# A change to a kernel

A Trainium2 kernel in Tile for eight cores. Each change is traced through the code before it is run; then its result is given, and at the end why.

## The inputs

From the reference program:

~~~python
D_MODEL = 1024
BATCH = 1
SEQ = 256
DEPTH = 2
CHUNK = 64
N_HEADS = 16
N_KV_HEADS = 4
HEAD_DIM = 64
WINDOW = 128
WINDOW_CHUNKS = WINDOW // CHUNK
BAND = WINDOW_CHUNKS * CHUNK
CONV_DIM = 512
CONV_WIDTH = 31
D_FF = 2816
N_EXPERTS = 8
TOP_K = 2
D_FF_EXPERT = 3584
ALPHA = (2.0 * DEPTH) ** 0.25
BETA = (8.0 * DEPTH) ** -0.25
LN_EPS = 1e-5
Q_DIM = N_HEADS * HEAD_DIM
KV_DIM = N_KV_HEADS * HEAD_DIM
IN_DIM = Q_DIM + 2 * KV_DIM + 2 * CONV_DIM + 2 * D_MODEL
N_DENSE = (DEPTH + 1) // 2
N_MOE = DEPTH // 2
MASK_VALUE = -1e30
kernel_name = "hybrid_conformer_swa_sink_moe_trunk"
~~~

The reference program's inputs, by name, type and shape, before any split over the cores:

~~~text
x: bfloat16 [1, 256, 1024]
c: bfloat16 [1, 1024]
w_ada: bfloat16 [2, 1024, 6144]
b_ada: bfloat16 [2, 6144]
w_in: bfloat16 [2, 1024, 4608]
conv_dw_w: bfloat16 [2, 31, 512]
conv_dw_b: bfloat16 [2, 512]
conv_ln_g: bfloat16 [2, 512]
conv_ln_b: bfloat16 [2, 512]
w_conv_out: bfloat16 [2, 512, 1024]
w_attn_out: bfloat16 [2, 1024, 1024]
attn_sinks: bfloat16 [2, 16]
w_o: bfloat16 [2, 1024, 1024]
post_ln_g: bfloat16 [2, 2, 1024]
post_ln_b: bfloat16 [2, 2, 1024]
ffn_w1: bfloat16 [1, 1024, 2816]
ffn_w3: bfloat16 [1, 1024, 2816]
ffn_w2: bfloat16 [1, 2816, 1024]
moe_router: bfloat16 [1, 1024, 8]
moe_w1: bfloat16 [1, 8, 1024, 3584]
moe_w3: bfloat16 [1, 8, 1024, 3584]
moe_w2: bfloat16 [1, 8, 3584, 1024]
~~~

## The kernel

This version passes the check below. Parts that the changes do not touch are left out, as marked.

~~~python
import numpy as np
import concourse.bass as bass
from concourse import mybir
BF = mybir.dt.bfloat16
F32 = mybir.dt.float32
ALU = mybir.AluOpType
ACTF = mybir.ActivationFunctionType
AX = mybir.AxisListType
ALL = [list(range(8))]
W8 = ("core_a", "core_b", "hbm")
ALPHA = 4.0 ** 0.25
EPS = 1e-5
PLAN = (1500, 1900, 0, 500, 700, 1800, 300, 300, 0, 1000, 3000, 1800, 700, 900, 0)
def input_shard_spec():
    return {
        "conv_dw_w": (None, None, W8),
        "conv_dw_b": (None, W8),
        "w_conv_out": (None, None, W8),
        "w_attn_out": (None, None, W8),
        "attn_sinks": (None, W8),
        "w_o": (None, None, W8),
        "ffn_w1": (None, None, W8),
        "ffn_w3": (None, None, W8),
        "ffn_w2": (None, None, W8),
        "moe_w1": (None, None, None, W8),
        "moe_w3": (None, None, None, W8),
        "moe_w2": (None, None, W8, None),
    }
# ... lines 29 to 41 left out
def kernel(tc, ins, outs):
    nc = tc.nc
    V, S, G, T, SP = nc.vector, nc.scalar, nc.gpsimd, nc.tensor, nc.sync
# ... lines 45 to 50 left out
    def ag(dst, src, pat, kind="repeat", **sizes):
        with tc.collective(replica_groups=ALL, shared_outs=[dst], sems=1) as cc:
            (s,) = cc.sems
            kw = {kind: pat}
            if sizes:
                kw["sizes"] = sizes
            n = cc.remote_dma_broadcast_einops(dst, src, remote_sem=s, **kw)
            cc.wait_inc(s, n, acquire=[dst])
    from contextlib import ExitStack
    ET = mybir.EngineType
    with ExitStack() as es:
        es.enter_context(tc.manual_schedule(engines={ET.PE, ET.Activation, ET.DVE, ET.Pool, ET.SP}))
        P = es.enter_context(tc.tile_pool(name="persist", bufs=1))
        PS = es.enter_context(tc.tile_pool(name="ps", bufs=1, space=bass.MemoryType.PSUM))
        def psum(shape, dt=F32, tag="mm", bufs=5):
            return PS.tile(shape, dt, tag=tag, bufs=bufs, name="ps_" + tag)
        def psum2(shape, dt=F32):
            return PS.tile(shape, dt, tag="aux", bufs=3, name="ps_aux")
        class Block:
            def __init__(self, dsts):
                self.cm = tc.collective(replica_groups=ALL, shared_outs=dsts, sems=len(dsts))
                self.cc = self.cm.__enter__()
                self.free = list(self.cc.sems)
            def send(self, dst, src, pat, kind="repeat", **sizes):
                s = self.free.pop(0)
                kw = {kind: pat}
                if sizes:
                    kw["sizes"] = sizes
                n = self.cc.remote_dma_broadcast_einops(dst, src, remote_sem=s, **kw)
                self.cc.wait_inc(s, n, acquire=[dst])
            def close(self):
                self.cm.__exit__(None, None, None)
        Wm = es.enter_context(tc.tile_pool(name="wmoe", bufs=1))
        w13 = [Wm.tile([128, 7168], BF, name=f"w13_{e}", tag=f"w13_{e}") for e in range(4)]
        Lw = es.enter_context(tc.tile_pool(name="l1w", bufs=1))
        X = es.enter_context(tc.tile_pool(name="xbuf", bufs=1))
        early_cm = tc.tile_pool(name="early", bufs=1)
        E = early_cm.__enter__()
        todo = []
        chain = []
        LIMIT = 1280 * 1024
        DATA = mybir.DependencyInfo(mybir.DependencyClass.Sync, mybir.DependencyReason.DATA)
        def wload(out, in_):
            n = 2
            for d_ in out.shape:
                n *= d_
            todo.append((out, in_, n))
        def burst(kb, after=None):
            left = kb * 1024
            while todo and left > 0:
                out, in_, n = todo.pop(0)
                left -= n
                d = SP.dma_start(out=out, in_=in_)
                if after is not None:
                    tc.add_manual_dep(d.ins, after.ins.name, DATA)
                tot = n
                for pd, pn in reversed(chain):
                    tot += pn
                    if tot > LIMIT:
                        tc.add_manual_dep(d.ins, pd.ins.name, DATA)
                        break
                chain.append((d, n))
        ev = {}
        plan = list(PLAN)
        def gate(inst):
            burst(plan.pop(0), inst)
        ones = P.tile([128, 128], BF, name="ones")
        V.memset(ones[:], 1.0)
        wide = P.tile([128, 512], BF, name="wide")
        V.memset(wide[:], 1.0)
        wada0t = E.tile([128, 8, 768], BF, name="wada0", tag="wada")
        wada0 = wada0t[:, :, 0:256]
        wada0b = wada0t[:, :, 256:768]
        vr = P.tile([88, 128], BF, name="vr")
        nudge = P.tile([1, 2], F32, name="nudge")
# ... lines 126 to 128 left out
        identf = P.tile([128, 128], F32, name="identf")
        SP.dma_start(out=identf[:], in_=ident_d[:, :])
        bada = P.tile([1, 2, 768], BF, name="bada")
# ... lines 132 to 134 left out
        def load_rest():
            S.dma_start(out=vr[8:40, :], in_=ins["post_ln_g"][:, :, :].rearrange("l i (k p) -> (l i k) p", p=128))
            S.dma_start(out=vr[40:72, :], in_=ins["post_ln_b"][:, :, :].rearrange("l i (k p) -> (l i k) p", p=128))
            S.dma_start(out=vr[72:80, :], in_=ins["conv_ln_g"][:, :].rearrange("l (k p) -> (l k) p", p=128))
            S.dma_start(out=vr[80:88, :], in_=ins["conv_ln_b"][:, :].rearrange("l (k p) -> (l k) p", p=128))
        xtok = E.tile([128, 2, 1024], BF, name="xtok")
        for i in range(2):
            wload(xtok[:, i, :], ins["x"][0, i * 128:(i + 1) * 128, :])
        def load_win(pool, l):
            w = pool.tile([128, 6144], BF, name=f"win{l}", tag=f"win{l}")[:, 0:5632].rearrange("p (k c) -> p k c", k=8)
            kv = (pid // 2) * 64
            segs = [(0, 64, pid * 64 + 1536), (64, 64, pid * 64 + 2048), (128, 128, pid * 128),
                    (256, 64, kv + 1024), (384, 64, kv + 1280),
                    (448, 128, pid * 128 + 2560), (576, 128, pid * 128 + 3584)]
            for off, n, src in segs:
                wload(w[:, :, off:off + n], ins["w_in"][l, :, bass.ds(src, n)].rearrange("(k p) c -> p k c", p=128))
            return w
        def load_small(pool, l, dma):
            d = {}
            d["dw"] = pool.tile([32, 2, 64], BF, name=f"dw{l}")
            V.memset(d["dw"][:], 0.0)
            dma(out=d["dw"][0:31, 0, :], in_=ins["conv_dw_w"][l, :, :])
            d["dwb"] = pool.tile([1, 64], BF, name=f"dwb{l}")
            dma(out=d["dwb"][:], in_=ins["conv_dw_b"][l:l + 1, :])
            d["sink"] = pool.tile([128, 1], BF, name=f"sink{l}")
            for h in range(2):
                dma(out=d["sink"][h * 64:(h + 1) * 64, :], in_=ins["attn_sinks"][l:l + 1, h:h + 1].to_broadcast([64, 1]))
            return d
        def load_outw(pool, l):
            d = {}
            ow = pool.tile([128, 2560], BF, name=f"ow{l}", tag=f"ow{l}")[:].rearrange("p (k c) -> p k c", c=128)
            d["wco"], d["wao"], d["wo"] = ow[:, 0:4, :], ow[:, 4:12, :], ow[:, 12:20, :]
            wload(d["wco"], ins["w_conv_out"][l, :, :].rearrange("(k p) c -> p k c", p=128))
            wload(d["wao"], ins["w_attn_out"][l, :, :].rearrange("(p k) c -> p k c", k=8))
            wload(d["wo"], ins["w_o"][l, :, :].rearrange("(p k) c -> p k c", k=8))
            return d
# ... lines 171 to 173 left out
        biast = P.tile([128, 2, 128], F32, name="biast")
# ... lines 175 to 180 left out
        fw1 = E.tile([128, 8, 352], BF, name="fw1")
        fw3 = E.tile([128, 8, 352], BF, name="fw3")
# ... lines 183 to 185 left out
        FM = (128, 128, 96)
        fw2 = []
        fw2src = ins["ffn_w2"][0, :, :].rearrange("(r f) c -> f r c", r=8)
        t01 = E.tile([128, 8, 2, 128], BF, name="fw201")
        wload(t01[:], ins["ffn_w2"][0, :, :].rearrange("(r f) c -> r f c", r=8)[:, 0:256, :].rearrange("r (f j) c -> f r (j c)", j=2).rearrange("f r (j c) -> f r j c", j=2))
        t2 = E.tile([128, 8, 128], BF, name="fw22")
# ... lines 192 to 194 left out
        ownrow = P.tile([128, 2, 3, 128], BF, name="ownrow")
        for a_, nm_ in enumerate(("post_ln_g", "post_ln_b")):
            wload(ownrow[:, a_, :, :], ins[nm_][:, :, bass.ds(pid * 128, 128)].rearrange("l i c -> (l i) c")[0:3, :].unsqueeze(0).to_broadcast([128, 3, 128]))
        ident = P.tile([128, 128], BF, name="ident")
        V.tensor_copy(ident[:], identf[:])
        onesf = P.tile([128, 128], F32, name="onesf")
        V.memset(onesf[:], 1.0)
        mhalf = P.tile([128, 2], F32, name="mhalf")
        V.memset(mhalf[:], -0.5)
        junk = P.tile([128, 128], BF, name="junk")
        def warm(n):
            ps = psum2([128, 512])
            for _ in range(n):
                T.matmul(ps[:], lhsT=ones[:], rhs=wide[:], start=True, stop=True)
        warm(8)
        zps, qbds = [], []
        def zero_pads(l):
            zp = (E if l == 0 else Lw).tile([128, 288], BF, name=f"zp{l}")
            G.memset(zp[:], 0.0)
            zps.append(zp)
            qbd = (E if l == 0 else Lw).tile([128, 4, 128], BF, name=f"qbd{l}")
            G.memset(qbd[:], 0.0)
            qbds.append(qbd)
        cps = psum2([128, 8], BF)
        T.transpose(cps[:, 0:8], vr[0:8, :], ident[0:8, 0:8])
        cT = P.tile([128, 8], F32, name="cT")
        V.tensor_copy(cT[:], cps[:, 0:8])
        ct = P.tile([128, 8], F32, name="ct")
        S.activation(ct[:], cT[:], ACTF.Tanh, scale=0.5)
        ch = P.tile([128, 8], F32, name="ch")
        V.tensor_scalar(ch[:], cT[:], 0.5, None, ALU.mult)
        cact = P.tile([128, 8], BF, name="cact")
        V.scalar_tensor_tensor(cact[:], ct[:], 1.0, ch[:], ALU.add, ALU.mult)
        def mod_tile(n, name):
            return P.tile([128, 8, n], F32, name=name)
        load_rest()
        def ada(blk, full, wt, l, boff, n, name):
            ps = psum2([128, 8])
            for j in range(n):
                for k in range(8):
                    T.matmul(ps[:, j:j + 1], lhsT=wt[:, k, j * 128:(j + 1) * 128], rhs=cact[:, k:k + 1], start=(k == 0), stop=False)
                T.matmul(ps[:, j:j + 1], lhsT=bada[0:1, l, boff + j * 128:boff + (j + 1) * 128], rhs=ones[0:1, 0:1], start=False, stop=True)
            own = P.tile([128, n], F32, name=name + "own")
            gate(V.tensor_copy(own[:], ps[:, 0:n]))
            blk.send(full[:], own[:], "R p f -> S p R f")
            return full[:].rearrange("p r j -> p (r j)").rearrange("p (a k) -> p a k", k=8)
        L_cm = tc.tile_pool(name="l0mix", bufs=1, reuse_waits="tile")
        L = L_cm.__enter__()
        def mixer_bufs(pool, l):
            return (pool.tile([128, 8, 68], F32, name=f"za{l}"), pool.tile([128, 8, 256], BF, name=f"atg{l}"),
                    pool.tile([128, 8, 256], BF, name=f"mga{l}"))
        mod0t, mod0bt = mod_tile(2, "mod0"), mod_tile(4, "mod0b")
        bufs0 = mixer_bufs(L, 0)
        xa0 = X.tile([128, 8, 132], F32, name="xa0", tag="xa")
        blk = Block([t[:] for t in (mod0t, mod0bt) + bufs0 + (xa0,)])
        mod0 = ada(blk, mod0t, wada0, 0, 0, 2, "mod0")
        def prep_layer(pool, l, sm):
            d = {}
            V.tensor_copy(sm["dw"][:, 1, :], sm["dw"][:, 0, :])
            ps = psum2([128, 32], BF)
            T.transpose(ps[:, 0:32], sm["dw"][:].rearrange("p h c -> p (h c)"), ident[0:32, 0:32])
            taps = pool.tile([128, 16, 2], F32, name=f"taps{l}")
            V.tensor_scalar(taps[:].rearrange("p a b -> p (a b)"), ps[:, 0:32], 0.5, None, ALU.mult)
            diag = pool.tile([128, 16, 64], BF, name=f"diag{l}")
            for h in range(2):
                sl = slice(h * 64, h * 64 + 64)
                G.tensor_tensor(diag[sl], ident[sl, sl].unsqueeze(1).to_broadcast([64, 16, 64]),
                                taps[sl, :, h:h + 1].to_broadcast([64, 16, 64]), ALU.mult)
            d["diag"] = diag
            d["dwb"] = sm["dwb"]
            f = pool.tile([128, 1], F32, name=f"sinkf{l}")
            V.tensor_copy(f[:], sm["sink"][:])
            d["sink"] = f
            return d
        zero_pads(0)
        pr0 = prep_layer(E, 0, sm0)
        xT = E.tile([128, 8, 256], BF, name="xT")
        for kk in range(4):
# ... lines 273 to 277 left out
            if kk % 2 == 0:
                V.tensor_copy(xT[:, 2 * kk:2 * kk + 2, :], tp[:, :, :])
            else:
                S.activation(xT[:, 2 * kk:2 * kk + 2, :], tp[:, :, :], ACTF.Copy)
        vps = psum2([128, 88], BF)
        T.transpose(vps[:, 0:88], vr[:], ident[0:88, 0:88])
        warm(3)
        vecs = P.tile([128, 88], F32, name="vecs")
        V.tensor_copy(vecs[:], vps[:, 0:88])
        axt0 = P.tile([128, 2, 128], F32, name="axt0")
        V.tensor_scalar(axt0[:], xtok[:, :, bass.ds(pid * 128, 128)], ALPHA, None, ALU.mult)
        def own_row(mod, part, sc, name):
            o = P.tile([128, 1], F32, name=name + "c")
            V.tensor_scalar(o[:], mod[:, part, bass.ds(pid, 1)], sc, None, ALU.mult)
            dg = P.tile([128, 128], F32, name=name + "d", tag="growd")
            V.tensor_scalar(dg[:], identf[:], o[:], None, ALU.mult)
            ps = psum2([128, 128])
            T.matmul(ps[:], lhsT=onesf[:], rhs=dg[:], start=True, stop=True)
            r = P.tile([128, 128], F32, name=name)
            V.tensor_copy(r[:], ps[:])
            return r
        def fold(mod, psc, psh, lnrow, name):
            Gt = P.tile([128, 8], F32, name=name + "G")
            Bt = P.tile([128, 8], F32, name=name + "B")
            g = vecs[:, 8 + lnrow * 8:16 + lnrow * 8]
            b = vecs[:, 40 + lnrow * 8:48 + lnrow * 8]
            o = P.tile([128, 8], F32, name=name + "o")
            V.tensor_scalar(o[:], mod[:, psc, :], 1.0, None, ALU.add)
            V.tensor_tensor(Gt[:], o[:], g, ALU.mult)
            V.tensor_tensor(Bt[:], o[:], b, ALU.mult)
            V.tensor_tensor(Bt[:], Bt[:], mod[:, psh, :], ALU.add)
            return Gt, Bt
        def stats(pool, parts, n, name):
            q = pool.tile([128, 4], F32, name=name + "q")
            ev["stats"] = V.tensor_reduce(q[:], parts.rearrange("p r f -> p f r"), AX.X, ALU.add)
            va = pool.tile([128, 2], F32, name=name + "va")
            V.scalar_tensor_tensor(va[:], q[:, 0:2], -1.0 / (n * n), q[:, 0:2], ALU.mult, ALU.mult)
            V.scalar_tensor_tensor(va[:], q[:, 2:4], EPS, va[:], ALU.add, ALU.add)
            s = pool.tile([128, 2], F32, name=name + "s")
            V.tensor_scalar(s[:], q[:, 0:2], 1.0 / n, None, ALU.mult)
            rstd = pool.tile([128, 2], F32, name=name + "r")
            G.tensor_tensor(rstd[:], va[:], mhalf[:], ALU.pow)
            nmr = pool.tile([128, 2], F32, name=name + "n")
            V.scalar_tensor_tensor(nmr[:], s[:, 0:2], -1.0, rstd[:], ALU.mult, ALU.mult)
            return s, rstd, nmr
        def xchg(blk, xa, pool, px, grow_, axt_, name):
            t = pool.tile([128, 2, 128], F32, name=name + "t", tag="xt32")
            pay = pool.tile([128, 132], F32, name=name + "pay", tag="pay")
            xv = pay[:, 0:128].bitcast(BF).rearrange("p (j c) -> p j c", j=2)
            for j in range(2):
                V.tensor_tensor(t[:, j, :], px[j][:], grow_[:], ALU.mult)
                V.scalar_tensor_tensor(xv[:, j, :], t[:, j, :], 1.0, axt_[:, j, :], ALU.mult, ALU.add, accum_out=pay[:, 128 + j:129 + j])
                g_ = S.activation(junk[:], xv[:, j, :], ACTF.Square, scale=1024 ** -0.5, accum_out=pay[:, 130 + j:131 + j])
            gate(g_)
            blk.send(xa[:], pay[:], "R p f -> S p R f")
            G.tensor_tensor(t[:], t[:], axt_[:], ALU.add)
            return t
        def residual(t, s, rstd, lnrow, name):
            o = P.tile([128, 2, 128], F32, name=name)
            for j in range(2):
                G.tensor_scalar(o[:, j, :], t[:, j, :], s[:, j:j + 1], rstd[:, j:j + 1], ALU.subtract, ALU.mult)
            G.tensor_tensor(o[:], o[:], ownrow[:, 0, lnrow:lnrow + 1, :].to_broadcast([128, 2, 128]), ALU.mult)
            G.tensor_tensor(o[:], o[:], ownrow[:, 1, lnrow:lnrow + 1, :].to_broadcast([128, 2, 128]), ALU.add)
            G.tensor_scalar(o[:], o[:], ALPHA, None, ALU.mult)
            return o
        def normed(pool, xa, s, rstd, nmr, name):
            xn = pool.tile([128, 2, 8, 128], BF, name=name + "xn", tag="xn")
            xj = [xa[:, :, j * 64:(j + 1) * 64].bitcast(BF) for j in range(2)]
            for hh in range(2):
                r = slice(4 * hh, 4 * hh + 4)
                V.tensor_scalar(xn[:, 0, r, :], xj[0][:, r, :], s[:, 0:1], rstd[:, 0:1], ALU.subtract, ALU.mult)
                if hh == 0:
                    S.activation(xn[:, 1, r, :], xj[1][:, r, :], ACTF.Identity, scale=rstd[:, 1:2], bias=nmr[:, 1:2])
                else:
                    V.tensor_scalar(xn[:, 1, r, :], xj[1][:, r, :], s[:, 1:2], rstd[:, 1:2], ALU.subtract, ALU.mult)
            return xn
        def to_channels(pool, xn, Gt, Bt, name):
            h = pool.tile([128, 8, 256], BF, name=name + "h", tag="h")
# ... lines 356 to 367 left out
        def mixer(blk, bufs, pool, l, h, win, pr, ow, mid=None, mid1=None, mid2=None):
            za, atg, mga = bufs
            def proj(c0):
                ps = psum([128, 256])
                for k in range(8):
                    T.matmul(ps[:], lhsT=win[:, k, c0:c0 + 128], rhs=h[:, k, :], start=(k == 0), stop=(k == 7))
                return ps
# ... lines 375 to 377 left out
            th = pool.tile([64, 256], BF, name=f"cvt{l}")
# ... lines 379 to 395 left out
            zpay = pool.tile([128, 68], F32, name=f"zpay{l}")
# ... lines 397 to 402 left out
            kT = pool.tile([128, 256], BF, name=f"kT{l}")
# ... lines 404 to 414 left out
            v2 = pool.tile([128, 3, 2, 64], BF, name=f"v2{l}")
            for d_ in range(2):
                S.activation(v2[:, :, d_, :], pv[:, :, :], ACTF.Copy)
            mx = pool.tile([128, 4], F32, name=f"mx{l}")
            sc = pool.tile([128, 4, 128], F32, name=f"sc{l}")
# ... lines 420 to 422 left out
            nm = pool.tile([128, 4], F32, name=f"nm{l}")
            sink = pr["sink"][:, 0:1]
            V.tensor_scalar(nm[:], mx[:], sink, -1.0, ALU.max, ALU.mult)
            den = pool.tile([128, 4], F32, name=f"den{l}")
            esk = pool.tile([128, 4], F32, name=f"esk{l}")
            pe = pool.tile([128, 4, 128], BF, name=f"pe{l}")
# ... lines 429 to 442 left out
            zn = pool.tile([128, 2, 8, 64], BF, name=f"zn{l}")
# ... lines 444 to 446 left out
            tg = pool.tile([128, 2, 256], F32, name=f"tg{l}")
            S.activation(tg[:, 0, :], psga[:], ACTF.Tanh, scale=0.5)
            S.activation(tg[:, 1, :], psgb[:], ACTF.Tanh, scale=0.5)
            pT = pool.tile([128, 4, 128], BF, name=f"pT{l}")
# ... lines 451 to 465 left out
            at = pool.tile([128, 4, 64], BF, name=f"at{l}")
# ... lines 467 to 471 left out
            zs = pool.tile([128, 4, 256], BF, name=f"zs{l}")
# ... lines 473 to 478 left out
            mg = pool.tile([128, 256], F32, name=f"mg{l}")
# ... lines 480 to 483 left out
            mg2 = pool.tile([128, 256], F32, name=f"mg2{l}")
            V.scalar_tensor_tensor(mg2[:], tg[:, 1, :], 1.0, pya[:], ALU.add, ALU.mult)
            mb = pool.tile([128, 256], BF, name=f"mb{l}")
# ... lines 487 to 491 left out
        def out_proj(l, ow, mga):
            px = [psum([128, 128]) for _ in range(2)]
            for j in range(2):
                for k in range(8):
                    T.matmul(px[j][:], lhsT=mga[:, k, j * 128:(j + 1) * 128], rhs=ow["wo"][:, k, :], start=(k == 0), stop=(k == 7))
            return px
        opsc = P.tile([128, 8], F32, name="opsc")
        V.tensor_scalar(opsc[:], mod0[:, 1, :], 1.0, None, ALU.add)
        hT = X.tile([128, 8, 256], BF, name="hT", tag="h")
        for k in range(8):
            if k % 3 == 2:
                S.activation(hT[:, k, :], xT[:, k, :], ACTF.Identity, scale=opsc[:, k:k + 1], bias=mod0[:, 0, k:k + 1])
            else:
                V.tensor_scalar(hT[:, k, :], xT[:, k, :], opsc[:, k:k + 1], mod0[:, 0, k:k + 1], ALU.mult, ALU.add)
        late = {}
        def mods0():
            late["mod0b"] = ada(blk, mod0bt, wada0b, 0, 256, 4, "mod0b")
            late["wada1"] = E.tile([128, 8, 768], BF, name="wada1", tag="wada")
            for i in range(4):
                wload(late["wada1"][:, 2 * i:2 * i + 2, :], ins["w_ada"][1, i * 256:(i + 1) * 256, bass.ds(pid * 768, 768)].rearrange("(k p) c -> p k c", p=128))
        mixer(blk, bufs0, L, 0, hT, win0, pr0, ow0, mods0)
        win1 = load_win(Lw, 1)
        ow1 = load_outw(Lw, 1)
        iota = P.tile([128, 512], F32, name="iota")
        wload(out=iota[:], in_=iota_d[:, :].to_broadcast([128, 512]))
        trif = P.tile([128, 128], F32, name="trif")
        wload(out=trif[:], in_=tri_d[:, :])
        pickf = P.tile([8, 16], F32, name="pickf")
        wload(out=pickf[:], in_=pick_d[:, :])
        rt = P.tile([128, 8, 8], BF, name="rt")
        wload(out=rt[:], in_=ins["moe_router"][0, :, :].rearrange("(k p) e -> p k e", p=128))
        rto = P.tile([128, 8], BF, name="rto")
        wload(out=rto[:], in_=ins["moe_router"][0, bass.ds(pid * 128, 128), :])
        def load_w13(t, e):
            v = t[:].rearrange("p (i k c) -> p i k c", i=2, k=8)
            for i, nm_ in enumerate(("moe_w1", "moe_w3")):
                for q in range(4):
                    wload(v[:, i, 2 * q:2 * q + 2, :], ins[nm_][0, e, q * 256:(q + 1) * 256, :].rearrange("(k p) c -> p k c", p=128))
        FO = (0, 128, 256, 320)
        def load_w2(t, e):
            v = t[:, 0:4096].rearrange("p (f c) -> p f c", f=4)
            for f in range(3):
                wload(v[:, f, :], ins["moe_w2"][0, e, FO[f]:FO[f] + 128, :])
            G.memset(v[0:64, 3, :], 0.0)
            wload(v[64:128, 3, :], ins["moe_w2"][0, e, 384:448, :])
        load_w13(w13[0], 0)
        load_w13(w13[1], 1)
        mga = bufs0[2]
        mod0b = late["mod0b"]
        g1r = own_row(mod0b, 0, 0.5, "g1r0")
        px = out_proj(0, ow0, mga)
        xa = xa0
        xt32 = xchg(blk, xa0, X, px, g1r, axt0, "x1")
        blk.close()
        warm(19)
        fG, fB = fold(mod0b, 2, 1, 0, "ffn")
        s_, r_, n_ = stats(X, xa[:, :, 128:132], 1024, "x1")
        xn = normed(X, xa, s_, r_, n_, "x1")
        hT = to_channels(X, xn, fG, fB, "x1")
        L_cm.__exit__(None, None, None)
        L_cm = tc.tile_pool(name="ffn", bufs=1, reuse_waits="tile")
        L = L_cm.__enter__()
        actg = [L.tile([128, 8, 256], BF, name=f"actg{j}") for j in range(3)]
        mod1t = mod_tile(6, "mod1")
        xa1 = X.tile([128, 8, 132], F32, name="xa1", tag="xa")
        blk = Block([actg[j][0:FM[j]] for j in range(3)] + [mod1t[:], xa1[:]])
        def fcols(w, k, j):
            return w[:, k, 256:352] if j == 2 else w[:, k, 0:256].rearrange("p (m two) -> p two m", two=2)[:, j, :]
        for j in range(3):
            M = FM[j]
# ... lines 562 to 567 left out
            sg_ = L.tile([128, 256], F32, name="fsg", tag="fsg", bufs=2)
            S.activation(sg_[0:M], pp[0][0:M, :], ACTF.Silu)
            ab = L.tile([128, 256], BF, name="fab", tag="fab", bufs=2)
            gate(V.tensor_tensor(ab[0:M], sg_[0:M], pp[1][0:M, :], ALU.mult))
            blk.send(actg[j][0:M], ab[0:M], "R p f -> S p R f")
            if j == 0:
                axt1 = residual(xt32, s_, r_, 0, "axt1")
                zero_pads(1)
        g2r = own_row(mod0b, 3, 1.0, "g2r0")
        pr1 = prep_layer(Lw, 1, sm1)
        S.activation(nudge[:, 0:1], nudge[:, 1:2], ACTF.Exp)
        mod1 = ada(blk, mod1t, late["wada1"], 1, 0, 6, "mod1")
        px = [psum([128, 128]) for _ in range(2)]
        for j in range(3):
            for t in range(2):
                for r in range(8):
                    T.matmul(px[t][:], lhsT=actg[j][0:FM[j], r, t * 128:(t + 1) * 128], rhs=fw2[j][0:FM[j], r, :],
                             start=(j == 0 and r == 0), stop=(j == 2 and r == 7))
        xa = xa1
        xt32 = xchg(blk, xa1, X, px, g2r, axt1, "x2")
        blk.close()
        L_cm.__exit__(None, None, None)
        warm(20)
        iG, iB = fold(mod1, 1, 0, 1, "inp")
        load_w13(w13[2], 2)
        s_, r_, n_ = stats(X, xa[:, :, 128:132], 1024, "x2")
        xn = normed(X, xa, s_, r_, n_, "x2")
        hT = to_channels(X, xn, iG, iB, "x2")
        early_cm.__exit__(None, None, None)
        Wb = es.enter_context(tc.tile_pool(name="wmoe2", bufs=1, reuse_waits="tile"))
        w13 += [Wb.tile([128, 7168], BF, name=f"w13_{e}", tag=f"w13_{e}") for e in range(4, 8)]
        w2 = [Wb.tile([128, 4096], BF, name=f"w2_{e}") for e in range(1)]
        load_w2(w2[0], 0)
        load_w13(w13[3], 3)
        gwo = P.tile([128, 8], F32, name="gwo")
        gbw = P.tile([128, 8, 16], F32, name="gbw")
        rST = P.tile([128, 16], F32, name="rST")
        iota1 = P.tile([128, 256], BF, name="iota1")
        tri = P.tile([128, 128], BF, name="tri")
        pick = P.tile([8, 16], BF, name="pick")
        axc = P.tile([128, 256], F32, name="axc")
        g1c = P.tile([128, 1], F32, name="g1c")
        def moe_prep1():
            late["g1r"] = own_row(mod1, 2, 0.5, "g1r1")
            hG, hB = fold(mod1, 4, 3, 2, "moe")
            late["h"] = hG, hB
            V.tensor_scalar(g1c[:], mod1[:, 2, bass.ds(pid, 1)], 0.5, None, ALU.mult)
            pax = psum2([128, 256])
            for j in range(2):
                T.transpose(pax[:, j * 128:(j + 1) * 128], axt2[:, j, :], identf[:])
            V.tensor_copy(axc[:], pax[:])
        def moe_prep2():
            hG, hB = late["h"]
            hGo = P.tile([128, 1], F32, name="hGo")
            V.tensor_copy(hGo[:], hG[:, bass.ds(pid, 1)])
            V.tensor_scalar(gwo[:], rto[:], hGo[:], None, ALU.mult)
            late["g2r"] = own_row(mod1, 5, 1.0, "g2r1")
            gbs = P.tile([128, 16], F32, name="gbs")
            V.tensor_tensor(gbw[:, :, 0:8], rt[:], hG[:].unsqueeze(2).to_broadcast([128, 8, 8]), ALU.mult)
            V.tensor_tensor(gbw[:, :, 8:16], rt[:], hB[:].unsqueeze(2).to_broadcast([128, 8, 8]), ALU.mult)
            V.tensor_reduce(gbs[:], gbw[:].rearrange("p k e -> p e k"), AX.X, ALU.add)
            pst = psum2([128, 16])
            T.matmul(pst[:, 0:16], lhsT=onesf[:], rhs=gbs[:], start=True, stop=True)
            V.tensor_copy(rST[:], pst[:, 0:16])
            V.tensor_copy(iota1[:], iota[:, 0:256])
            V.tensor_copy(tri[:], trif[:])
            V.tensor_copy(pick[:], pickf[:])
        L_cm = tc.tile_pool(name="l1mix", bufs=1, reuse_waits="tile")
        L = L_cm.__enter__()
        bufs1 = mixer_bufs(L, 1)
        mga = bufs1[2]
        xa2 = X.tile([128, 8, 132], F32, name="xa2", tag="xa")
        sa = P.tile([128, 8, 16], F32, name="sa3")
        blk = Block([t[:] for t in bufs1 + (xa2, sa)])
        axt2 = residual(xt32, s_, r_, 1, "axt2")
        mixer(blk, bufs1, L, 1, hT, win1, pr1, ow1, None, moe_prep1, moe_prep2)
        px = out_proj(1, ow1, mga)
        pxc = psum([128, 256])
        for k in range(8):
            T.matmul(pxc[:], lhsT=ow1["wo"][:, k, :], rhs=mga[:, k, :], start=(k == 0), stop=(k == 7))
        xa = xa2
        xt32 = xchg(blk, xa2, X, px, late["g1r"], axt2, "x3")
        xf = P.tile([128, 256], F32, name="xf3")
        V.scalar_tensor_tensor(xf[:], pxc[:], g1c[:], axc[:], ALU.mult, ALU.add)
        pl = psum2([128, 2, 8])
        for j in range(2):
            T.matmul(pl[:, j, :], lhsT=xf[:, j * 128:(j + 1) * 128], rhs=gwo[:], start=True, stop=True)
        so = P.tile([128, 16], F32, name="so3")
        ev["so"] = V.tensor_copy(so[:], pl[:, :, :].rearrange("p j e -> p (j e)"))
        warm(14)
        blk.send(sa[:], so[:], "R p f -> S p R f")
        blk.close()
        hG, hB = late["h"]
        g2row = late["g2r"]
        L_cm.__exit__(None, None, None)
        Mo = es.enter_context(tc.tile_pool(name="moe", bufs=1, reuse_waits="tile"))
        w2.append(Mo.tile([128, 4096], BF, name="w2_1"))
        load_w2(w2[1], 1)
        load_w13(w13[4], 4)
        ring = [psum([128, 2, 256]) for _ in range(5)]
        for i, t in enumerate(ring):
            if i < 2:
                V.memset(t[:], 0.0)
            else:
                S.activation(t[:], onesf[:].unsqueeze(1).to_broadcast([128, 4, 128]).rearrange("p a b -> p (a b)") if False else biast[:].rearrange("p v k -> p (v k)").unsqueeze(1).to_broadcast([128, 2, 256]), ACTF.Copy, scale=0.0)
        s4, rstd, nmr = stats(Mo, xa[:, :, 128:132], 1024, "m3")
        xn = X.tile([128, 2, 8, 128], BF, name="x3xn", tag="xn")
        for hh in range(2):
            r = slice(4 * hh, 4 * hh + 4)
            S.activation(xn[:, 1, r, :], xa[:, r, 64:128].bitcast(BF), ACTF.Identity, scale=rstd[:, 1:2], bias=nmr[:, 1:2])
        s20 = Mo.tile([128, 2, 8], F32, name="s20")
        V.tensor_reduce(s20[:].rearrange("p j c -> p (j c)"), sa[:].rearrange("p r f -> p f r"), AX.X, ALU.add)
        lg = Mo.tile([128, 2, 8], F32, name="lg")
        m8 = Mo.tile([128, 2, 8], F32, name="m8")
        burst(9999, ev["so"])
        for j in range(2):
            V.scalar_tensor_tensor(lg[:, j, :], s20[:, j, :], rstd[:, j:j + 1], rST[:, 8:16], ALU.mult, ALU.add)
            V.scalar_tensor_tensor(lg[:, j, :], rST[:, 0:8], nmr[:, j:j + 1], lg[:, j, :], ALU.mult, ALU.add)
        for j in range(2):
            V.max(m8[:, j, :], lg[:, j, :])
        mask = Mo.tile([128, 2, 8], BF, name="mask")
        V.tensor_tensor(mask[:], lg[:], m8[:, :, 1:2].to_broadcast([128, 2, 8]), ALU.is_ge)
        V.tensor_scalar(xn[:, 0, 0:4, :], xa[:, 0:4, 0:64].bitcast(BF), s4[:, 0:1], rstd[:, 0:1], ALU.subtract, ALU.mult)
        pc = psum2([8, 1])
        for j in range(2):
            T.matmul(pc[:, 0:1], lhsT=mask[:, j, :], rhs=ones[:, 0:1], start=(j == 0), stop=(j == 1))
        pr = psum2([128, 2, 8])
        T.matmul(pr[:, 0, :], lhsT=tri[:], rhs=mask[:, 0, :], start=True, stop=True)
        T.matmul(pr[:, 1, :], lhsT=ones[:], rhs=mask[:, 0, :], start=True, stop=False)
        T.matmul(pr[:, 1, :], lhsT=tri[:], rhs=mask[:, 1, :], start=False, stop=True)
        cb = Mo.tile([8, 128], BF, name="cb")
        V.tensor_copy(cb[:], pc[:, 0:1].to_broadcast([8, 128]))
        po = psum2([128, 16])
        T.matmul(po[:, 0:16], lhsT=cb[:], rhs=pick[:], start=True, stop=True)
        warm(4)
        rk1 = Mo.tile([128, 2, 8], F32, name="rk1")
        V.scalar_tensor_tensor(rk1[:], pr[:, :, :], 1.0, mask[:], ALU.add, ALU.mult)
        V.tensor_scalar(xn[:, 0, 4:8, :], xa[:, 4:8, 0:64].bitcast(BF), s4[:, 0:1], rstd[:, 0:1], ALU.subtract, ALU.mult)
        ni = Mo.tile([1, 16], mybir.dt.int32, name="ni")
        V.tensor_scalar(ni[:, 8:16], po[0:1, 8:16], 1.0, 256.0, ALU.max, ALU.min)
        V.tensor_scalar(ni[:, 0:7], po[0:1, 0:7], 512.0, None, ALU.min)
        V.tensor_scalar(ni[:, 7:8], po[0:1, 7:8], 256.0, 512.0, ALU.subtract, ALU.min)
        pog = Mo.tile([128, 8], F32, name="pog")
        V.tensor_copy(pog[:], po[:, 0:8])
# ... lines 712 to 718 left out
        def shapes(e):
            T.move_shape([sr[T][e]], [[(1, cnts[e])]])
            V.move_shape([sr[V][e]], [[(1, cnts[e])]])
            S.move_shape([sr[S][e]], [[(1, cnts[e])]])
            S.move_shape([sr2[e]], [[(1, cnts[e]), (256, 2)]])
        hms, acts, pes = {}, {}, {}
        turn = [0]
        def bank():
            turn[0] += 1
            return ring[turn[0] % 5]
        y = Lw.tile([128, 6144], BF, name="y", tag="win1")[:].rearrange("p (m s) -> p m s", m=8)
        sgs = [[Mo.tile([128, 2, 256], BF, name=f"sg{i}{fp}") for i in range(2)] for fp in range(2)]
        for t in sgs[0] + sgs[1]:
            G.memset(t[:], 0.0)
        def onehot(e):
            shapes(e)
            pe_ = Mo.tile([128, 2, 256], BF, name="pe", tag="pe", bufs=2)
            for j in range(2):
                V.tensor_scalar(pe_[:, j, :], iota1[:], rk1[:, j, e:e + 1], None, ALU.is_equal)
            pes[e] = pe_
        def gather(e, half):
            if half == 0:
                shapes(e)
                hms[e] = Mo.tile([128, 8, 256], BF, name="hm", tag="hm", bufs=2)
            hm = hms[e]
            pss = []
            for kk in (2 * half, 2 * half + 1):
# ... lines 746 to 750 left out
                pss.append(ps)
            for n_, kk in enumerate((2 * half, 2 * half + 1)):
                for i in range(2):
                    k = 2 * kk + i
                    ps = pss[n_]
                    if n_ == 0:
                        V.tensor_scalar(hm[:, k, :].shape_from_register(sr[V][e]), ps[:, i, :].shape_from_register(sr[V][e]),
                                        hG[:, k:k + 1], hB[:, k:k + 1], ALU.mult, ALU.add)
                    else:
                        S.activation(hm[:, k, :].shape_from_register(sr[S][e]), ps[:, i, :].shape_from_register(sr[S][e]),
                                     ACTF.Identity, scale=hG[:, k:k + 1], bias=hB[:, k:k + 1])
        def up(e, fp):
            if fp == 0:
                acts[e] = Mo.tile([128, 4, 256], BF, name="act", tag="act", bufs=2)
            act = acts[e]
            w = w13[e][:].rearrange("p (i k c) -> p i k c", i=2, k=8)
            pp = [bank(), bank()]
            for i in range(2):
                for f in range(2):
                    o_ = FO[2 * fp + f]
                    for k in range(8):
                        T.matmul(pp[i][:, f, :].shape_from_register(sr[T][e]), lhsT=w[:, i, k, o_:o_ + 128],
                                 rhs=hms[e][:, k, :].shape_from_register(sr[T][e]), start=(k == 0), stop=(k == 7))
            sg = sgs[fp][e % 2]
            if fp == 0:
                S.activation(sg[:].shape_from_register(sr2[e]), pp[0][:].shape_from_register(sr2[e]), ACTF.Silu)
            else:
                S.activation(sg[:, 0, :].shape_from_register(sr[S][e]), pp[0][:, 0, :].shape_from_register(sr[S][e]), ACTF.Silu)
                S.activation(sg[64:128, 1, :].shape_from_register(sr[S][e]), pp[0][64:128, 1, :].shape_from_register(sr[S][e]), ACTF.Silu)
            V.tensor_tensor(act[:, 2 * fp:2 * fp + 2, :], sg[:], pp[1][:], ALU.mult)
        def down(e):
            w = w2[e][:, 0:4096].rearrange("p (f c) -> p f c", f=4)
            for mp in range(4):
                ps = bank()
                for i in range(2):
                    m = 2 * mp + i
                    for f in range(4):
                        T.matmul(ps[:, i, :].shape_from_register(sr[T][e]), lhsT=w[:, f, m * 128:(m + 1) * 128],
                                 rhs=acts[e][:, f, :].shape_from_register(sr[T][e]), start=(f == 0), stop=(f == 3))
                if e < 7:
                    dst = y[:, 2 * mp:2 * mp + 2, bass.ds(offs[e], 256)]
                else:
                    dst = y[:, 2 * mp:2 * mp + 2, 256:768][:, :, bass.ds(off7[0], 256)]
                if mp % 2 == 0:
                    V.tensor_copy(dst, ps[:])
                else:
                    S.activation(dst, ps[:], ACTF.Copy)
        onehot(0)
        gather(0, 0)
# ... lines 800 to 805 left out
        sl = Mo.tile([128, 2, 8], F32, name="sl")
        G.tensor_tensor(sl[:], rk1[:], pog[:].unsqueeze(1).to_broadcast([128, 2, 8]), ALU.add)
        eq = Mo.tile([128, 2, 2, 8], F32, name="eq")
        V.tensor_tensor(eq[:, 0, :, :], lg[:], m8[:, :, 0:1].to_broadcast([128, 2, 8]), ALU.is_ge)
        G.tensor_tensor(eq[:, 1, :, :], mask[:], eq[:, 0, :, :], ALU.subtract)
        for a_ in range(2):
            G.tensor_tensor(eq[:, a_, :, :], eq[:, a_, :, :], sl[:], ALU.mult)
        slot = Mo.tile([128, 4], F32, name="slot")
        V.tensor_reduce(slot[:], eq[:].rearrange("p a j e -> p (a j) e"), AX.X, ALU.add)
        gate = Mo.tile([128, 2, 2], F32, name="gate")
        G.tensor_tensor(gate[:, 0, :].unsqueeze(2), m8[:, :, 0:1], m8[:, :, 1:2], ALU.subtract)
        S.activation(gate[:, 0, :], gate[:, 0, :], ACTF.Tanh, scale=0.5)
        G.tensor_scalar(gate[:, 1, :], gate[:, 0, :], -0.5, 0.5, ALU.mult, ALU.add)
        G.tensor_scalar(gate[:, 0, :], gate[:, 0, :], 0.5, 0.5, ALU.mult, ALU.add)
        ow_ = Lw.tile([128, 2560], BF, name="pgq", tag="ow1")
        pg = ow_[:, 0:1024].rearrange("p (j s) -> p j s", j=2)
        pg2 = Mo.tile([128, 512], BF, name="pg2")
        for j in range(2):
            G.tensor_scalar(pg[:, j, :], iota[:], slot[:, j:j + 1], gate[:, 0, j:j + 1], ALU.is_equal, ALU.mult)
            G.tensor_scalar(pg2[:], iota[:], slot[:, 2 + j:3 + j], gate[:, 1, j:j + 1], ALU.is_equal, ALU.mult)
            G.tensor_tensor(pg[:, j, :], pg[:, j, :], pg2[:], ALU.add)
        grow = X.tile([128, 2, 1024], BF, name="grow", tag="h")
        wload(grow[0:1, 0, :], ins["post_ln_g"][1, 1:2, :])
        wload(grow[0:1, 1, :], ins["post_ln_b"][1, 1:2, :])
        Q = ow_[:, 1024:2048].rearrange("p (t s) -> p t s", t=4)
        axt3 = residual(xt32, s4, rstd, 2, "axt3")
        for e in range(8):
            up(e, 0)
# ... lines 834 to 838 left out
            if e < 6:
                t = (Wm if e < 4 else Wb).tile([128, 7168], BF, name=f"w2_{e + 2}", tag=f"w13_{e}")
                load_w2(t, e + 2)
                if e < 3:
                    load_w13(w13[e + 5], e + 5)
                burst(9999)
                w2.append(t)
            if e < 6:
                onehot(e + 2)
            if e > 0:
                down(e - 1)
            if 2 <= e < 6:
                t = e - 2
                pw = psum2([128, 512])
                gs = slice((t % 2) * 512, (t % 2) * 512 + 512)
                T.matmul(pw[:], lhsT=ones[0:1, :], rhs=grow[0:1, t // 2, gs], start=True, stop=True)
                S.activation(grow[:, t // 2, gs], pw[:], ACTF.Copy)
                pq = psum2([128, 256], BF)
                for j in range(2):
                    T.transpose(pq[:, j * 128:(j + 1) * 128], pg[:, j, t * 128:(t + 1) * 128], ident[:])
                V.tensor_copy(Q[:, t, :], pq[:, 0:256])
        ya = Wb.tile([128, 7168], BF, name="ya", tag="w13_7")[:, 0:4096].rearrange("p (h r s) -> p h r s", h=2, r=8)
        xa = X.tile([128, 8, 132], F32, name="xaf", tag="xa")
        blk = Block([ya[:, 0], ya[:, 1], xa[:]])
        yS = ow_[:, 2048:2560].rearrange("p (t s) -> p t s", t=4)
        px = [psum([128, 128]) for _ in range(2)]
        def combine(h):
            psS = psum2([128, 2, 128])
            for i in range(2):
                for r in range(8):
                    T.matmul(psS[:, i, :], lhsT=ya[:, h, r, i * 128:(i + 1) * 128], rhs=ident[:], start=(r == 0), stop=(r == 7))
            V.tensor_tensor(yS[:, 2 * h:2 * h + 2, :], psS[:, :, :], g2row[:].unsqueeze(1).to_broadcast([128, 2, 128]), ALU.mult)
            for j in range(2):
                for i in range(2):
                    t = 2 * h + i
                    T.matmul(px[j][:], lhsT=Q[:, t, j * 128:(j + 1) * 128], rhs=yS[:, t, :], start=(t == 0), stop=(t == 3))
        blk.send(ya[:, 0], y[:, :, 0:256], "R p S f -> S p R f", kind="rearrange")
        down(7)
        warm(4)
        blk.send(ya[:, 1], y[:, :, 256:512], "R p S f -> S p R f", kind="rearrange")
        combine(0)
        warm(4)
        combine(1)
        pay = Mo.tile([128, 132], F32, name="pay")
        xv = pay[:, 0:128].bitcast(BF).rearrange("p (j c) -> p j c", j=2)
        for j in range(2):
            V.scalar_tensor_tensor(xv[:, j, :], px[j][:], 1.0, axt3[:, j, :], ALU.mult, ALU.add, accum_out=pay[:, 128 + j:129 + j])
            S.activation(junk[:], xv[:, j, :], ACTF.Square, scale=1024 ** -0.5, accum_out=pay[:, 130 + j:131 + j])
        blk.send(xa[:], pay[:], "R p f -> S p R f")
        blk.close()
        s4f, rstdf, nmrf = stats(Mo, xa[:, :, 128:132], 1024, "fin")
        ot = X.tile([128, 2, 1024], BF, name="ot", tag="xn")
        os_ = [ot[:, j, :] for j in range(2)]
        xj = [xa[:, :, j * 64:(j + 1) * 64].bitcast(BF) for j in range(2)]
        S.activation(os_[1].rearrange("p (r c) -> p r c", r=8), xj[1], ACTF.Identity, scale=rstdf[:, 1:2], bias=nmrf[:, 1:2])
        V.tensor_scalar(os_[0].rearrange("p (r c) -> p r c", r=8), xj[0], s4f[:, 0:1], rstdf[:, 0:1], ALU.subtract, ALU.mult)
        for j in range(2):
            V.tensor_tensor(os_[j], os_[j], grow[:, 0, :], ALU.mult)
# ... lines 897 to 899 left out
~~~

## The check

Each version is built for the chip and then run in the instruction-level simulator with its race detector on. The run must end, and the outputs must be finite and agree with the reference within bounds. A version can fail by a data race, a semaphore race, a deadlock, NaN or inf, wrong values, a read of memory that it has not written, or a refusal by the build. The simulator fills memory that was never written with NaN and refuses most reads of bytes that still belong to an earlier tile. Tile gives a tile its slot at its first write; tiles of one tag take their slots in the order in which the code first writes them, while other ready work may be reordered; a deadlock over slots is found when the kernel is built. The race detector takes semaphore waits and drains, with what follows from them, as order. Queue order serves between TensorE's matmuls and transposes, except in the row-tile case below; on another engine it does not order a compute instruction's write after an earlier compute instruction's read, whatever the distance. It also counts as data races, when nothing orders them, two engines on one PSUM bank and 32-partition quadrant, reads included; two matmuls from different row tiles of one tiling mode into one bank and quadrant; and two Pool instructions in which different Q7 cores both read or both write the same 16 partitions, the cores being counted from each operand's start partition. A wait on an engine's compute instruction covers its earlier compute instructions. Most reads of SBUF or PSUM bytes last written under another tensor's name are refused, padding included.

## Change 1, to the kernel above

~~~diff
--- before.py
+++ after.py
@@ -10,7 +10,7 @@
 W8 = ("core_a", "core_b", "hbm")
 ALPHA = 4.0 ** 0.25
 EPS = 1e-5
-PLAN = (1500, 1900, 0, 500, 700, 1800, 300, 300, 0, 1000, 3000, 1800, 700, 900, 0)
+PLAN = (1500, 2000, 0, 500, 600, 1900, 0, 0, 300, 3000, 0, 2000, 600, 800, 0)
 def input_shard_spec():
     return {
         "conv_dw_w": (None, None, W8),
@@ -307,7 +307,7 @@
             V.tensor_tensor(Bt[:], o[:], b, ALU.mult)
             V.tensor_tensor(Bt[:], Bt[:], mod[:, psh, :], ALU.add)
             return Gt, Bt
-        def stats(pool, parts, n, name):
+        def stats(pool, parts, n, name, between=None):
             q = pool.tile([128, 4], F32, name=name + "q")
             ev["stats"] = V.tensor_reduce(q[:], parts.rearrange("p r f -> p f r"), AX.X, ALU.add)
             va = pool.tile([128, 2], F32, name=name + "va")
@@ -317,6 +317,8 @@
             V.tensor_scalar(s[:], q[:, 0:2], 1.0 / n, None, ALU.mult)
             rstd = pool.tile([128, 2], F32, name=name + "r")
             G.tensor_tensor(rstd[:], va[:], mhalf[:], ALU.pow)
+            if between:
+                between(s, rstd)
             nmr = pool.tile([128, 2], F32, name=name + "n")
             V.scalar_tensor_tensor(nmr[:], s[:, 0:2], -1.0, rstd[:], ALU.mult, ALU.mult)
             return s, rstd, nmr
@@ -539,6 +541,7 @@
         mga = bufs0[2]
         mod0b = late["mod0b"]
         g1r = own_row(mod0b, 0, 0.5, "g1r0")
+        g2r = own_row(mod0b, 3, 1.0, "g2r0")
         px = out_proj(0, ow0, mga)
         xa = xa0
         xt32 = xchg(blk, xa0, X, px, g1r, axt0, "x1")
@@ -554,7 +557,7 @@
         actg = [L.tile([128, 8, 256], BF, name=f"actg{j}") for j in range(3)]
         mod1t = mod_tile(6, "mod1")
         xa1 = X.tile([128, 8, 132], F32, name="xa1", tag="xa")
-        blk = Block([actg[j][0:FM[j]] for j in range(3)] + [mod1t[:], xa1[:]])
+        blk = Block([actg[j][0:FM[j]] for j in range(3)] + [xa1[:], mod1t[:]])
         def fcols(w, k, j):
             return w[:, k, 256:352] if j == 2 else w[:, k, 0:256].rearrange("p (m two) -> p two m", two=2)[:, j, :]
         for j in range(3):
@@ -573,10 +576,8 @@
             if j == 0:
                 axt1 = residual(xt32, s_, r_, 0, "axt1")
                 zero_pads(1)
-        g2r = own_row(mod0b, 3, 1.0, "g2r0")
         pr1 = prep_layer(Lw, 1, sm1)
         S.activation(nudge[:, 0:1], nudge[:, 1:2], ACTF.Exp)
-        mod1 = ada(blk, mod1t, late["wada1"], 1, 0, 6, "mod1")
         px = [psum([128, 128]) for _ in range(2)]
         for j in range(3):
             for t in range(2):
@@ -585,6 +586,7 @@
                              start=(j == 0 and r == 0), stop=(j == 2 and r == 7))
         xa = xa1
         xt32 = xchg(blk, xa1, X, px, g2r, axt1, "x2")
+        mod1 = ada(blk, mod1t, late["wada1"], 1, 0, 6, "mod1")
         blk.close()
         L_cm.__exit__(None, None, None)
         warm(20)
@@ -602,6 +604,7 @@
         gwo = P.tile([128, 8], F32, name="gwo")
         gbw = P.tile([128, 8, 16], F32, name="gbw")
         rST = P.tile([128, 16], F32, name="rST")
+        gbs = P.tile([128, 16], F32, name="gbs")
         iota1 = P.tile([128, 256], BF, name="iota1")
         tri = P.tile([128, 128], BF, name="tri")
         pick = P.tile([8, 16], BF, name="pick")
@@ -621,17 +624,16 @@
             hGo = P.tile([128, 1], F32, name="hGo")
             V.tensor_copy(hGo[:], hG[:, bass.ds(pid, 1)])
             V.tensor_scalar(gwo[:], rto[:], hGo[:], None, ALU.mult)
-            late["g2r"] = own_row(mod1, 5, 1.0, "g2r1")
-            gbs = P.tile([128, 16], F32, name="gbs")
             V.tensor_tensor(gbw[:, :, 0:8], rt[:], hG[:].unsqueeze(2).to_broadcast([128, 8, 8]), ALU.mult)
             V.tensor_tensor(gbw[:, :, 8:16], rt[:], hB[:].unsqueeze(2).to_broadcast([128, 8, 8]), ALU.mult)
             V.tensor_reduce(gbs[:], gbw[:].rearrange("p k e -> p e k"), AX.X, ALU.add)
+            S.activation(iota1[:], iota[:, 0:256], ACTF.Copy)
+            S.activation(tri[:], trif[:], ACTF.Copy)
+            S.activation(pick[:], pickf[:], ACTF.Copy)
+        def moe_prep3():
             pst = psum2([128, 16])
             T.matmul(pst[:, 0:16], lhsT=onesf[:], rhs=gbs[:], start=True, stop=True)
-            V.tensor_copy(rST[:], pst[:, 0:16])
-            V.tensor_copy(iota1[:], iota[:, 0:256])
-            V.tensor_copy(tri[:], trif[:])
-            V.tensor_copy(pick[:], pickf[:])
+            S.activation(rST[:], pst[:, 0:16], ACTF.Copy)
         L_cm = tc.tile_pool(name="l1mix", bufs=1, reuse_waits="tile")
         L = L_cm.__enter__()
         bufs1 = mixer_bufs(L, 1)
@@ -649,40 +651,43 @@
         xt32 = xchg(blk, xa2, X, px, late["g1r"], axt2, "x3")
         xf = P.tile([128, 256], F32, name="xf3")
         V.scalar_tensor_tensor(xf[:], pxc[:], g1c[:], axc[:], ALU.mult, ALU.add)
+        warm(3)
         pl = psum2([128, 2, 8])
         for j in range(2):
             T.matmul(pl[:, j, :], lhsT=xf[:, j * 128:(j + 1) * 128], rhs=gwo[:], start=True, stop=True)
         so = P.tile([128, 16], F32, name="so3")
         ev["so"] = V.tensor_copy(so[:], pl[:, :, :].rearrange("p j e -> p (j e)"))
-        warm(14)
+        moe_prep3()
+        warm(11)
         blk.send(sa[:], so[:], "R p f -> S p R f")
         blk.close()
         hG, hB = late["h"]
-        g2row = late["g2r"]
         L_cm.__exit__(None, None, None)
         Mo = es.enter_context(tc.tile_pool(name="moe", bufs=1, reuse_waits="tile"))
         w2.append(Mo.tile([128, 4096], BF, name="w2_1"))
+        load_w13(w13[4], 4)
         load_w2(w2[1], 1)
-        load_w13(w13[4], 4)
+        load_w13(w13[5], 5)
         ring = [psum([128, 2, 256]) for _ in range(5)]
-        for i, t in enumerate(ring):
-            if i < 2:
-                V.memset(t[:], 0.0)
-            else:
-                S.activation(t[:], onesf[:].unsqueeze(1).to_broadcast([128, 4, 128]).rearrange("p a b -> p (a b)") if False else biast[:].rearrange("p v k -> p (v k)").unsqueeze(1).to_broadcast([128, 2, 256]), ACTF.Copy, scale=0.0)
-        s4, rstd, nmr = stats(Mo, xa[:, :, 128:132], 1024, "m3")
+        for t in ring:
+            S.activation(t[:], biast[:].rearrange("p v k -> p (v k)").unsqueeze(1).to_broadcast([128, 2, 256]), ACTF.Copy, scale=0.0)
+        s20 = Mo.tile([128, 2, 8], F32, name="s20")
+        lg = Mo.tile([128, 2, 8], F32, name="lg")
+        m8 = Mo.tile([128, 2, 8], F32, name="m8")
+        nr = Mo.tile([128, 2], F32, name="nr")
+        def logits(s_m, rstd_m):
+            V.tensor_reduce(s20[:].rearrange("p j c -> p (j c)"), sa[:].rearrange("p r f -> p f r"), AX.X, ALU.add)
+            for j in range(2):
+                V.scalar_tensor_tensor(s20[:, j, :], rST[:, 0:8], s_m[:, j:j + 1], s20[:, j, :], ALU.mult, ALU.subtract)
+            V.tensor_scalar(nr[:], rstd_m[:], -1.0, None, ALU.mult)
+            for j in range(2):
+                V.scalar_tensor_tensor(lg[:, j, :], s20[:, j, :], nr[:, j:j + 1], rST[:, 8:16], ALU.mult, ALU.add)
+        s4, rstd, nmr = stats(Mo, xa[:, :, 128:132], 1024, "m3", logits)
+        burst(9999, ev["so"])
         xn = X.tile([128, 2, 8, 128], BF, name="x3xn", tag="xn")
         for hh in range(2):
             r = slice(4 * hh, 4 * hh + 4)
             S.activation(xn[:, 1, r, :], xa[:, r, 64:128].bitcast(BF), ACTF.Identity, scale=rstd[:, 1:2], bias=nmr[:, 1:2])
-        s20 = Mo.tile([128, 2, 8], F32, name="s20")
-        V.tensor_reduce(s20[:].rearrange("p j c -> p (j c)"), sa[:].rearrange("p r f -> p f r"), AX.X, ALU.add)
-        lg = Mo.tile([128, 2, 8], F32, name="lg")
-        m8 = Mo.tile([128, 2, 8], F32, name="m8")
-        burst(9999, ev["so"])
-        for j in range(2):
-            V.scalar_tensor_tensor(lg[:, j, :], s20[:, j, :], rstd[:, j:j + 1], rST[:, 8:16], ALU.mult, ALU.add)
-            V.scalar_tensor_tensor(lg[:, j, :], rST[:, 0:8], nmr[:, j:j + 1], lg[:, j, :], ALU.mult, ALU.add)
         for j in range(2):
             V.max(m8[:, j, :], lg[:, j, :])
         mask = Mo.tile([128, 2, 8], BF, name="mask")
@@ -730,6 +735,7 @@
         sgs = [[Mo.tile([128, 2, 256], BF, name=f"sg{i}{fp}") for i in range(2)] for fp in range(2)]
         for t in sgs[0] + sgs[1]:
             G.memset(t[:], 0.0)
+        LAG = 2
         def onehot(e):
             shapes(e)
             pe_ = Mo.tile([128, 2, 256], BF, name="pe", tag="pe", bufs=2)
@@ -761,7 +767,7 @@
                                      ACTF.Identity, scale=hG[:, k:k + 1], bias=hB[:, k:k + 1])
         def up(e, fp):
             if fp == 0:
-                acts[e] = Mo.tile([128, 4, 256], BF, name="act", tag="act", bufs=2)
+                acts[e] = Mo.tile([128, 4, 256], BF, name="act", tag="act", bufs=LAG + 2)
             act = acts[e]
             w = w13[e][:].rearrange("p (i k c) -> p i k c", i=2, k=8)
             pp = [bank(), bank()]
@@ -839,14 +845,16 @@
             if e < 6:
                 t = (Wm if e < 4 else Wb).tile([128, 7168], BF, name=f"w2_{e + 2}", tag=f"w13_{e}")
                 load_w2(t, e + 2)
-                if e < 3:
-                    load_w13(w13[e + 5], e + 5)
+                if e < 2:
+                    load_w13(w13[e + 6], e + 6)
                 burst(9999)
                 w2.append(t)
             if e < 6:
                 onehot(e + 2)
-            if e > 0:
-                down(e - 1)
+            if e >= LAG:
+                down(e - LAG)
+            if e == 1:
+                g2row = own_row(mod1, 5, 1.0, "g2r1")
             if 2 <= e < 6:
                 t = e - 2
                 pw = psum2([128, 512])
@@ -862,23 +870,27 @@
         blk = Block([ya[:, 0], ya[:, 1], xa[:]])
         yS = ow_[:, 2048:2560].rearrange("p (t s) -> p t s", t=4)
         px = [psum([128, 128]) for _ in range(2)]
-        def combine(h):
+        def slots(h):
             psS = psum2([128, 2, 128])
             for i in range(2):
                 for r in range(8):
                     T.matmul(psS[:, i, :], lhsT=ya[:, h, r, i * 128:(i + 1) * 128], rhs=ident[:], start=(r == 0), stop=(r == 7))
             V.tensor_tensor(yS[:, 2 * h:2 * h + 2, :], psS[:, :, :], g2row[:].unsqueeze(1).to_broadcast([128, 2, 128]), ALU.mult)
+        def scatter(h):
             for j in range(2):
                 for i in range(2):
                     t = 2 * h + i
                     T.matmul(px[j][:], lhsT=Q[:, t, j * 128:(j + 1) * 128], rhs=yS[:, t, :], start=(t == 0), stop=(t == 3))
+        for e in range(8 - LAG, 7):
+            down(e)
         blk.send(ya[:, 0], y[:, :, 0:256], "R p S f -> S p R f", kind="rearrange")
         down(7)
-        warm(4)
+        warm(12)
         blk.send(ya[:, 1], y[:, :, 256:512], "R p S f -> S p R f", kind="rearrange")
-        combine(0)
-        warm(4)
-        combine(1)
+        slots(0)
+        slots(1)
+        scatter(0)
+        scatter(1)
         pay = Mo.tile([128, 132], F32, name="pay")
         xv = pay[:, 0:128].bitcast(BF).rearrange("p (j c) -> p j c", j=2)
         for j in range(2):
~~~

### Trace

1. The diff, in order.
 - `PLAN`: 15 entries before and after; the sizes of the DMA bursts change.
 - `stats`: optional `between(s, rstd)` ahead of `nmr`.
 - `g2r` (layer 0) moves before `out_proj`; tag `growd`, one aux PSUM slot.
 - Second `Block`: `xa1` and `mod1t` swap places; `ada(... "mod1")` moves behind `xchg(... "x2")`.
 - `gbs` is hoisted; three casts move from V to S; `moe_prep3` holds the `pst` matmul and the `rST` copy.
 - `warm` counts change; the second `g2row` is built at `e == 1`.
 - Load order: w13[4], w2[1], w13[5]; in the loop w13[6] and w13[7].
 - All five ring banks are zeroed by S; the logits are rewritten with `nr`.
 - `LAG = 2`, `act` bufs 2 to 4, `down` delayed, `combine` split into `slots` and `scatter`.

2. Gate count. Printed gates: mod0, mod0b, x1, three `fab`, mod1, x2, x3, which is 9. Fifteen entries leave 6, three per mixer (its gate lines are left out). New running sums in KB: 1500, 3500, 3500, 4000, 4600, 6500 (x1), 6500, 6500, 6800 (third `fab`), 9800 (x2), 9800 (mod1), 11800, 12400, 13200, 13200. The swap of the x2 and mod1 gates matches 3000 followed by 0.

3. Is every load issued before its first reader? In the queue, in KB as `wload` counts, besides the wada0 pieces: xtok 512, win0 1280, ow0 640, fw1 and fw3 1408, t01 512, t2 192, ownrow 192, together 4736. The wada1 pieces add 4 x 384, to 6272. win1 ends at 7552, ow1 at 8192, iota at 8320, rto near 8370, w13[0] near 10162, w13[1] near 11954.
 - The FFN begins at 6500 and needs fw1 and fw3, issued by 4736.
 - mod1 begins at 9800 and needs 6272. Even a few hundred KB of unseen queue entries leave room.
 - Mixer 1 needs 8192 at 9800. `moe_prep2` reads rt, rto, iota, trif and pickf, all by about 8370.
 - Everything else waits for `burst(9999, ev["so"])`, and `ev["so"]` is set before it. Closed.

4. Do semaphores still match sends? `self.free.pop(0)` hands them out in order: actg0, actg1, actg2, then xa1 from `xchg`, then mod1t from `ada`. The new list has exactly that order, and `blk.close()` comes after both. `fold(mod1, ...)` reads behind mod1t's `wait_inc(... acquire=[dst])`. The early pool, which holds wada1, closes after the moved matmuls. Closed.

5. Can the early `g2r` collide with `g1r`? The row tiles are named g1r0 and g2r0, and the base already kept g1r1 and g2r1 alive together until x3, so names separate them. The shared `growd` slot is read by g1r's matmul before g2r's first write, and no instruction between depends on g2r. `mod0b` was already being read for `g1r`. Closed.

6. Who writes `rST`, `gbs`, `iota1`, `tri` and `pick` first? `gbs` is filled by `V.tensor_reduce` in `moe_prep2`, inside the mixer. `moe_prep3` runs after it, reads `gbs` on PE and writes `rST` by ScalarE from PSUM. The Trainium skill allows ScalarE to read PSUM, and Copy is a plain activation. `logits` reads `rST` later. `iota1` holds integers to about 256, exact in bf16 as before.

7. Logits by value. `s20 = rST*s - s20`; `nr = -rstd`; `lg = s20*nr + rST[8:16]`, which is `rstd*raw - rstd*mean*rST[0:8] + rST[8:16]`. The old form gave the same with `nmr = -mean*rstd`. `between` runs after `s` and after the Pool `pow`; Tile adds that cross-engine wait. `m8` and `lg` keep their later readers. Closed by the algebra.

8. Ring. Each bank gets `biast` times 0.0 on S. `biast` is finite, being the mask table (its builder is partly left out), so the result is zero or minus zero. All 512 columns are covered: `(v k)` is 256, broadcast over 2.

9. `LAG` by hand. e=0: up(0), w2[2] appended, no down. e=1: up(1), no down, `g2row` built. e=2: up(2), down(0). e=5: down(3). e=7: down(5). Then `range(6, 7)` gives down(6), the first send of `y[:, :, 0:256]`, then down(7) into `256:768`. Live `act` tiles at up(2) are 0, 1, 2, so four slots suffice. The overlapping `y` writes keep ascending e in code order, so a later expert still overwrites the earlier tail. w2[e] exists at down(e).

10. Stale bytes in the two new `act` slots? `V.tensor_tensor(act[:, 2*fp:2*fp+2, :], sg[:], pp[1][:], ...)` writes both halves in full for fp 0 and 1. `sg` was memset and the banks zeroed. Nothing unwritten is read.

11. Weights. w13[5] is now queued before the loop; w13[6] and w13[7] at e=0 and e=1, before up(6) and up(7). `w2_{e+2}` takes tag `w13_{e}` after up(e), as its position shows. SP waits for PE on up(e), and up(e) waits for nothing behind that load. No cycle.

12. Tail. `slots(0)` and `slots(1)` take two aux slots of three. `px[0]` and `px[1]` have one bank each, start at t=0 and stop at t=3, and no other group enters those banks between. `yS` is written in both halves before `scatter`. First writes of `px` come after the last ring reader, down(7).

13. `own_row(mod1, 5, ...)` at e=1: V, PE, V with ordinary shapes. It lies two trips before `pw` at e=2, and `bass.ds(pid, 1)` is used on V as before.

14. Space. Growth is 2 x 2048 bytes for `act` plus `nr`. Printed tiles at the MoE stage, rounded to 32 bytes: wmoe 57344, wmoe2 65536, Lw about 21632, X about 14304, persist about 23776, moe about 33536; together about 216128. The Trainium skill gives about 208 KiB usable after the descriptor scratch. If every one-shot tag (`bada`, `vr`, `wide`, `axt0`, the row tiles) holds its bytes to the end and the scratch is a full 16 KiB, the total is about 3 KiB too large. The printed lines fix neither condition: Tile releases each tile after its last accessor, and no DMA is issued from the Pool queue in the printed code. The question stays open and is the main risk.

15. Weighing. Data order, semaphores, slots, values and first writes close in steps 2 to 13. The only doubt is a build refusal over SBUF space, conditional on how dead persistent tiles and the scratch are counted. The riskiest new access is the delayed `down(e - LAG)` reading `acts[e - 2]`, closed by `bufs=LAG + 2`. The forecast is a pass, with a refusal for space as the main alternative.

Verdict before the run: it passes the check (chance of passing: 62 in 100).

### Result

The version was refused by the build.

~~~text
ValueError: Not enough space for pool "moe" with 32.75 kb per partition, max_allocated=0 in MemoryType.SB. There was 29.53125 kb per partition left
Pool allocated at kernel.py:666
~~~

## Trying a fix

Step 14 found it: its 33536 bytes for moe are the message's 32.75 kb, against 29.53125 kb left, so 3296 bytes are missing. The fourth `act` slot gives 2048; `pg2` in the `yS` columns gives 1024 and `pay` under X's tag 544, together 3616.

~~~diff
--- before.py
+++ after.py
@@ -768,5 +768,5 @@
         def up(e, fp):
             if fp == 0:
-                acts[e] = Mo.tile([128, 4, 256], BF, name="act", tag="act", bufs=LAG + 2)
+                acts[e] = Mo.tile([128, 4, 256], BF, name="act", tag="act", bufs=LAG + 1)
             act = acts[e]
             w = w13[e][:].rearrange("p (i k c) -> p i k c", i=2, k=8)
@@ -826,9 +826,9 @@
         ow_ = Lw.tile([128, 2560], BF, name="pgq", tag="ow1")
         pg = ow_[:, 0:1024].rearrange("p (j s) -> p j s", j=2)
-        pg2 = Mo.tile([128, 512], BF, name="pg2")
+        pg2 = ow_[:, 2048:2560]
         for j in range(2):
             G.tensor_scalar(pg[:, j, :], iota[:], slot[:, j:j + 1], gate[:, 0, j:j + 1], ALU.is_equal, ALU.mult)
-            G.tensor_scalar(pg2[:], iota[:], slot[:, 2 + j:3 + j], gate[:, 1, j:j + 1], ALU.is_equal, ALU.mult)
-            G.tensor_tensor(pg[:, j, :], pg[:, j, :], pg2[:], ALU.add)
+            G.tensor_scalar(pg2, iota[:], slot[:, 2 + j:3 + j], gate[:, 1, j:j + 1], ALU.is_equal, ALU.mult)
+            G.tensor_tensor(pg[:, j, :], pg[:, j, :], pg2, ALU.add)
         grow = X.tile([128, 2, 1024], BF, name="grow", tag="h")
         wload(grow[0:1, 0, :], ins["post_ln_g"][1, 1:2, :])
@@ -892,5 +892,5 @@
         scatter(0)
         scatter(1)
-        pay = Mo.tile([128, 132], F32, name="pay")
+        pay = X.tile([128, 132], F32, name="pay", tag="pay")
         xv = pay[:, 0:128].bitcast(BF).rearrange("p (j c) -> p j c", j=2)
         for j in range(2):
~~~

The moe pool falls to about 29920 bytes against 30240 left. Three `act` slots suffice: `down(e - 3)` precedes `up(e, 0)` in code order. `pg2` is last read long before `slots` writes `yS`, and the x3 payload is sent long before `pay` is written, so no slot cycle arises. The remaining risk is a race or value fault in the rest of the change that the refusal hid. Chance of passing: 77 in 100.

The patched version passed the check.

The run confirms that the pool fits and that the rest of the change passes; the patched version was not run on a chip. The patch cures the fault by asking for less space, and `LAG = 2` stays. It gives up the fourth `act` slot, and ties `yS` to the last use of `pg2` and the last `pay` to the x3 payload's. No run tested a hunk alone, though the sizes say that all three savings are needed.

## Why change 1 failed

A pool is refused when its whole footprint exceeds what the pools still open have left; the message gives that rule. Before the change `act` had two slots and there was no `nr`, so `Mo` took 4128 bytes less, 29408, and fitted with 832 to spare. `nr` alone, 32 bytes, would have fitted too. The move of `gbs` stays inside `P` and adds nothing there.

On a chip. The build refuses this version, so no program exists and nothing reaches a chip.

The trace in hindsight. Step 14 reached the right sum, then left the question open with "Tile releases each tile after its last accessor". A release frees a slot for reuse within its tag; it does not shrink an open pool. `P`, `Wm`, `Lw`, `X` and `Wb` are entered on `es` and stay open, and a name such as `axt0` has a slot of its own, so its bytes remain reserved when `Mo` is opened.

The second escape, "no DMA is issued from the Pool queue", was also unsupported: the Trainium skill's SBUF page gives about 208 KiB usable without that condition. Removing 4128 bytes from the step's own sum gives 212000, below about 212,800, which agrees with the passing kernel. The full count was therefore consistent.

Step 15 then called the refusal conditional and forecast a pass.

Two smaller slips did not bear on the result. Step 13 puts the `own_row` at `e == 1` two trips before `pw` at e=2; it is one trip. Step 3 says that everything else waits for `burst(9999, ev["so"])`, but by its own sums the mixer 1 gates reach 13200 and so already issue `w13[0]` and `w13[1]`, and the loads queued after that burst leave by the loop's own `burst(9999)`.

To carry over. When a change raises `bufs` on a tag, or adds or enlarges a tile, in a nearly full SBUF, add the new bytes to the full reserved size of every pool still open, dead tiles included, and compare with the roughly 208 KiB that the Trainium skill gives. Test the same count on the passing kernel before setting an overrun aside.
